# A change to a kernel

A Trainium2 kernel in raw Bass. Each change is traced through the code before it is run; then its result is given, and at the end why.

## The inputs

From the reference program:

~~~python
D_MODEL = 1024
BATCH = 1
SEQ = 256
DEPTH = 2
N_MIXERS = 2
N_A = (DEPTH + 1) // 2
N_B = DEPTH // 2
EPS = 1e-6
A_HEADS = 4
A_DQK = D_MODEL // 8
A_DV = D_MODEL // 4
A_CHUNK = 64
A_TOK = 2 * A_HEADS * A_DQK + 2 * A_HEADS * A_DV + 2 * A_HEADS
B_HEADS = 16
B_KV_HEADS = 2
B_GROUP = B_HEADS // B_KV_HEADS
B_HD = D_MODEL // 16
B_WINDOW = 128
B_BLOCK = 128
B_TOK = (B_HEADS + 2 * B_KV_HEADS) * B_HD
ROT_DIM = B_HD // 4
ROPE_THETA = 500000.0
N_MEM = 256
M_HEADS = 4
M_HD = D_MODEL // 8
M_Q = M_HEADS * M_HD
A_IN = A_TOK + M_Q
B_IN = B_TOK + M_Q
A_OUT = A_HEADS * A_DV + M_Q
B_OUT = B_HEADS * B_HD + M_Q
D_FF = 256 * ((8 * D_MODEL // 3 + 255) // 256)
DEPTH_2 = 1
CHUNK = 64
SSD_EXPAND = 2
SSD_INNER = SSD_EXPAND * D_MODEL
SSD_HEAD_DIM = 64
SSD_HEADS = SSD_INNER // SSD_HEAD_DIM
SSD_GROUPS = 4
SSD_HPG = SSD_HEADS // SSD_GROUPS
SSD_STATE = 128
SSD_CONV = 4
SSD_XBC = SSD_INNER + 2 * SSD_GROUPS * SSD_STATE
SCONV_DIM = D_MODEL
SCONV_K = 3
def setup_inputs(seed=0):
    out = dict(first_inputs(seed))
    for name, value in second_inputs(seed + 1).items():
        if name != "x":
            out[name + "_2"] = value
    return out
def setup_inputs(seed=0):
    import zlib
    import numpy as np
    out = dict(_drawn_inputs(seed))
    spreads = {}
    factors = {'mem_norm_g': 8.0,
     'ffn2_norm_g': 2.892,
     'xa_q_norm_g': 8.0,
     'xa_k_norm_g': 8.0,
     'a_h_norm_g': 3.782,
     'b_q_norm_g': 8.0,
     'b_k_norm_g': 8.0,
     'b_sinks': 200.0,
     'ssd_conv_b_2': 30.692,
     'norm_mix_w_2': 3.495,
     'd_skip_2': 57.0,
     'ssd_norm_w_2': 41.845,
     'norm_ffn_w_2': 5.353}
    for name, (base, spread) in spreads.items():
        noise = np.random.default_rng([zlib.crc32(name.encode()), seed]).standard_normal(out[name].shape)
        drawn = base * np.exp(spread * noise) if base else spread * noise
        out[name] = __import__('jax').numpy.asarray(drawn.astype(out[name].dtype))
    for name, factor in factors.items():
        out[name] = (out[name] * factor).astype(out[name].dtype)
    return out
~~~

## The kernel

This version passes the check below. Parts that the changes do not touch are left out, as marked.

~~~python
from contextlib import ExitStack
import concourse.bass as bass
import numpy as np
from concourse import mybir
F32 = mybir.dt.float32
F32R = mybir.dt.float32r
I32 = mybir.dt.int32
U16 = mybir.dt.uint16
ALU = mybir.AluOpType
ACT = mybir.ActivationFunctionType
AXX = mybir.AxisListType.X
P = 128
T = 256
D = 1024
DT = D // P
FF = 2816
NI = FF // 256
RING = 3
UNIT = 2048
EPS = 1e-6
NEG = -1e30
A_HD, M_HD, B_HD = 128, 128, 64
A_TOK, A_GATES = 3080, 3072
B_TOK = 1280
# ... lines 25 to 30 stand in the diff
    def __call__(self, step):
        self.n += 1
        assert step not in self.found, step
        self.found[step] = self.n
        return 1
    def at(self, step):
        return self.known[step] if self.known else 1
def plan_units():
    first, opens = {}, []
# ... lines 40 to 46 stand in the diff
    add("mixa_out", "d" * (A_OUT // 256))
    add("ffn1", ffn)
    add("ffn2", ffn)
    add("mixb", "d" * 7)
# ... lines 51 to 65 left out
def build(nc, a, out, known=None):
    U, OPENS = plan_units()
# ... lines 68 to 70 left out
    vec, act_, pe_, pool_, root_ = (counts[e] for e in ("vec", "act", "pe", "pool", "root"))
    with ExitStack() as ctx:
        def sb(name, shape, dt=F32):
            return ctx.enter_context(nc.sbuf_tensor(name, shape, dt))
        def sem(name):
            return ctx.enter_context(nc.semaphore(name))
        w_raw = sb("w_raw", [P, RING, UNIT])
        w_hi = sb("w_hi", [P, RING, UNIT], F32R)
        w_lo = sb("w_lo", [P, RING, UNIT], F32R)
# ... lines 80 to 89 stand in the diff
        ident = sb("ident", [P, P])
        ones = sb("ones", [P, P])
        cols = sb("cols", [P, 3, P])
        mask = sb("mask", [P, 384])
# ... lines 94 to 98 left out
        gain_qk = sb("gain_qk", [P, 2])
        rope = band[:, 384:416].rearrange("p (k t) -> p k t", k=2)
        turn_q, turn_k = (band[:, 416 + 64 * k:480 + 64 * k].rearrange("p (k t d) -> p k t d", k=2, t=2) for k in range(2))
        gain_bq, gain_bk = band[:, 544:608], band[:, 608:672]
# ... lines 103 to 113 stand in the diff
        pos = KB(39, 1).bitcast(I32)[:, 0:2]
        sq_out = tiles(KB(0, 8), D)
        gate_s, h_s = tiles(KB(8, 2)), tiles(KB(10, 2))
# ... lines 117 to 129 left out
        w_split = sem("w_split")
        w_used = sem("w_used")
# ... lines 132 to 137 left out
        a_stored, nm_landed = (sem(n) for n in ("a_stored", "nm_landed"))
        rows_stored = sem("rows_stored")
        rows_landed = [sem(f"rows_landed{k}") for k in range(2)]
        acc_ready = sem("acc_ready")
        turned = sem("turned")
        fin_loaded = sem("fin_loaded")
        x_new = sem("x_new")
        xh_ready, xl_ready = sem("xh_ready"), sem("xl_ready")
# ... lines 146 to 151 stand in the diff
            v = w.rearrange("(k p) c -> p k c", p=P)[:, :, bass.ds(c, 256)]
# ... lines 153 to 162 left out
        def gu_src(f, half, i):
            gate, up, at, _ = FFNS[f]
            rows_ = slice(512 * half, 512 * half + 512)
            return tuple(w[rows_, :].rearrange("(k p) c -> p k c", p=P)[:, :, bass.ds(i * 256 + o, 256)] for w, o in ((gate, 0), (up, at)))
        def down_src(f, i):
            return d_src(FFNS[f][3], i * 256)
# ... lines 169 to 197 left out
        PHASES = [("mem", "mem", None), ("ffn0", "ffn0", None), ("mixa", "mix0", 0.5), ("ffn1", "ffn1", 1.0),
# ... lines 199 to 203 left out
        norm_of = {p[0]: (n, p[1], p[2]) for n, p in enumerate(PHASES)}
# ... lines 205 to 207 left out
        def quarters(n):
            return QUARTERS if n < len(PHASES) - 1 else ((0, 0), (0, 1), (1, 0), (1, 1))
        def quarter(tt, half):
            return ps[:, 2 * half + tt, :]
        def turn_bank(n, k):
            name = PHASES[n][0]
            if n < 2:
                return k // 2
            if name.startswith("ffn"):
                return 6 + k // 2 % 2
            return (4 + (U[{"ssd": "dt"}.get(name, name)] + 2) % RING, STAT)[k // 2 % 2]
        def block_of(n, k):
            if n == 0:
                return ps[:, (0, 1, 2, 3, 6, STAT, 0, 1)[k], (k // 6) * T:(k // 6) * T + T]
            return ps[:, turn_bank(n, k), (k % 2) * T:(k % 2) * T + T]
        def normed_of(n):
            return (xg_hi, xg_lo) if n else (y_hi, y_lo)
        nth = {int(p[0][3:]): k for k, p in enumerate(q for q in PHASES if q[0].startswith("ffn"))}
        a_q, a_k = tiles(KB(0, 4)), tiles(KB(4, 4))
        a_nm, a_v = tiles(KB(8, 4)), tiles(KB(16, 8), D)
        a_e, a_s = tiles(KB(24, 6), 384), tiles(KB(30, 6), 384)
# ... lines 229 to 234 stand in the diff
        u_col = small[:, 0:8]
        GA = [4 + (U["mixa"] + k) % RING for k in range(3)]
        MA = min(GA[2], GA[0])
        PAIRS = ((GA[1], STAT), (GA[2], GA[0]))
        xq_a, xq_arows, xsq_arows = tiles(KB(44, 4)), tiles(KB(36, 4), 512), tiles(KB(40, 4), 512)
        p_a, pt_a = tiles(KB(0, 8)), tiles(KB(8, 8))
# ... lines 241 to 274 left out
        s_gate = {("ga", tt): KB(16 + 4 * tt, 4) for tt in range(2)}
        s_gate.update({("gb", tt): g.rearrange("p a b -> p (a b)") for tt, g in enumerate((s_in, s_cv))})
        s_br = tiles(KB(32, 4), 512)
        s_merged = tiles(KB(36, 8), D)
        r_half = sb("r_half", [P, 2])
        def gate_bank(g, tt):
            return (4 + (U["ga"] + tt) % RING) if g == 0 else (2, 4 + (U["ga"] + 2) % RING)[tt]
        A_BANK = ((0, 3), (1, 2))
        B_BANK = tuple(tuple(4 + (U["sproj"] - k) % RING if k else 7 for k in ks) for ks in ((3, 2), (1, 0)))
        ssd_small = sb("ssd_small", [P, 274])
        dt_bias, a_log = ssd_small[0:32, 0:1], ssd_small[0:32, 1:2]
        d_col, d_all = ssd_small[:, 2:18], ssd_small[:, 18:50]
        dt_col = ssd_small[:, 50:114]
        bias_col = ssd_small[:, 114:210]
        rise_col = ssd_small[:, 210:274].rearrange("p (b h) -> p h b", b=2)
        GB = [4 + (U["mixb"] + k) % RING for k in range(3)]
        Q_BANKS = ((GB[0], GB[1]), (GB[2], STAT))
        TURNS = [(kind, 4 * b + h) for kind, b in (("T", 0), ("S", 2), ("T", 1), ("S", 3), ("T", 2), ("T", 3)) for h in range(4)]
        BANK = {("S", h): (0, 1, 2, 3, GB[0], GB[1], 2, 3)[h] for h in range(8)}
        BANK.update({step: GB[i % 3] for i, step in enumerate(TURNS)})
        def query_r(b):
            return b_r[:, :, 4 * b:4 * b + 4]
        def half(b, h):
# ... lines 298 to 311 left out
        GATED_AT = {12: (0,), 14: (1,), 15: (2,), 17: (3,), 20: (4, 5), 21: (6, 7)}
        SQUARED_AT = {13: (0,), 15: (1,), 16: (2,), 18: (3,), 21: (4, 5), 22: (6, 7)}
        def conv_tile(c):
            return 16 + 2 * c if c < 4 else 2 * (c - 4)
        def bank(u):
            return 4 + u % RING
        def wide(ap, n=2):
            return ap.unsqueeze(1).broadcast_to([ap.shape[0], n, ap.shape[1]])
        A_rows = nc.dram_tensor("ssd_decay_rows", (32, T), F32).ap()
        a_spread = nc.dram_tensor("mixer_rows", (4, T), F32).ap()
        block = ctx.enter_context(nc.Block())
        def mem_quarter(eng, q):
            c = slice(256 * q, 256 * q + 256)
            eng.dma_start(memin[:, :, c], a["mem"][0].rearrange("(k p) d -> p k d", p=P)[:, :, c]).then_inc(mem_loaded[q], 16)
        def key_piece(eng, j):
            dst = w_raw[:, j // 4, 512 * (j % 4):512 * (j % 4) + 512]
            eng.dma_start(dst, a["mem_w_kv"][P * j:P * j + P, 0:512]).then_inc(piece_landed[j // 4, j % 4], 16)
        @block.sync
        def _(sp):
            def load(u, src, i=0, split_cols=False):
                if isinstance(i, int) and u + 6 * i >= NU:
                    return
                if u >= RING:
                    sp.wait_ge(w_split, u - RING + 1 + 6 * i)
                raw = w_raw[:, u % RING, :]
                width = UNIT // len(src)
                for j, part in enumerate(src):
                    if split_cols:
                        dst = raw.rearrange("p (k c) -> p k c", k=4)[:, :, 256 * j:256 * j + 256]
                    else:
                        dst = raw[:, width * j:width * j + width].rearrange("p (k c) -> p k c", k=part.shape[1])
                    sp.dma_start(dst, part).then_inc(piece_landed[u, j] if u < 2 else w_landed[u % RING], 16)
            def load_gates(u, w):
                sp.wait_ge(w_split, u - RING + 1)
                raw = w_raw[:, u % RING, :].rearrange("p (k c) -> p k c", c=256)
                v = w.rearrange("(k p) c -> p k c", p=P)
                sp.dma_start(raw[:, :, 0:32], v[:, :, A_GATES:A_GATES + 32]).then_inc(w_landed[u % RING], 16)
                sp.dma_start(raw[:, :, 32:256], v[:, :, A_GATES + 4:A_GATES + 228]).then_inc(w_landed[u % RING], 16)
# ... lines 350 to 356 stand in the diff
                gate_up(0, 0)
                gate_up(1, 0)
# ... lines 359 to 371 stand in the diff
                sp.wait_ge(pool_done, pool_.at("rows 0"))
                for at, ap, n, tile in vec_rows[2:]:
                    w = ap.shape[1]
                    for c in range(0, P, w):
                        sp.dma_start(rows[at:at + n, tile, c:c + w], ap).then_inc(loaded, 16)
                for j in range(2):
                    sp.dma_start(gate_bias[:, j:j + 1], a["a_gate_b"][0][4 * j:4 * j + 4].unsqueeze(1)).then_inc(loaded, 16)
# ... lines 379 to 396 left out
            def mixa():
# ... lines 398 to 413 left out
            def mixb():
# ... lines 415 to 422 left out
            def ssd():
# ... lines 424 to 472 left out
        def _(pool):
# ... lines 474 to 491 left out
            def mixb():
# ... lines 493 to 496 left out
            def mixa():
# ... lines 498 to 508 left out
            def ssd():
# ... lines 510 to 522 left out
            def ffn(f):
                base = (NI - 1) * nth[f]
                def cut(i):
                    for tt in range(2):
                        pool.wait_ge(ffn_h, 2 * (NI * nth[f] + i) + tt + 1)
                        pool.tensor_copy(h_words[:, :, tt::2], h_s[:, tt].bitcast(U16).rearrange("p (b c w) -> p w b c", w=2, c=P)).then_inc(ffn_cut, 1)
                def join(i):
# ... lines 530 to 541 stand in the diff
                elif name in ("mixa", "mixb", "ssd"):
                    {"mixa": mixa, "mixb": mixb, "ssd": ssd}[name]()
        @block.scalar
        def _(act):
            roots = [0]
            def round_(u, i=0):
                if isinstance(i, int) and u + 6 * i >= NU:
                    return
                act.wait_ge(w_landed[u % RING], 32 * (u // RING + (u % RING == 2)) + 64 * i)
                if u >= RING:
                    act.wait_ge(w_used, u - RING + 1 + 6 * i)
                act.activation(w_hi[:, u % RING, :], w_raw[:, u % RING, :], ACT.Copy).then_inc(w_rounded, 1)
# ... lines 554 to 601 left out
            def ffn(f, n, gain):
# ... lines 603 to 605 left out
                else:
# ... lines 607 to 614 left out
                    for j in range(2):
                        act.wait_ge(pe_done, pe_.at("M kT"))
                        act.activation(mem_k[:, 2 * j:2 * j + 2], tiles(ps[:, j, :]), ACT.Copy).then_inc(act_done, act_(f"M kT {j}"))
                if f:
# ... lines 619 to 654 stand in the diff
                def columns(k):
                    act.wait_ge(pe_done, pe_.at(f"M turn {k // 2}"))
                    act.activation(y_hi[:, k], block_of(n, k), ACT.Identity, scale=col(gain, k)).then_inc(xh_ready, 1)
                for j, ks in enumerate(KEY_ORDER):
# ... lines 659 to 666 left out
                for tt in range(2):
                    act.wait_ge(rs_vec, root_.at(f"norm {n}") + 3)
                    act.wait_ge(w_used, u + 2)
                    act.activation(key_rows[:, 512 * tt:512 * tt + 512], ps[:, 4 + tt, :], ACT.Identity,
                                   scale=mem_r[:, tt:tt + 1]).then_inc(act_done, act_(f"M k {tt}"))
# ... lines 672 to 694 left out
            def mixa(n, gain):
# ... lines 696 to 1022 left out
        def _(dve):
            roots = [0]
            def split(u, i=0):
                if isinstance(i, int) and u + 6 * i >= NU:
                    return
                s = u % RING
                dve.wait_ge(w_rounded, u + 1 + 6 * i)
                dve.tensor_tensor(w_lo[:, s, :], w_raw[:, s, :], w_hi[:, s, :].bitcast(F32),
                                  ALU.subtract).then_inc(w_split, 1)
# ... lines 1032 to 1107 left out
            def evac(dst, u, i=0, scale=1.0, r=None, at=None):
                dve.wait_ge(w_used, u + 1 + 6 * i)
                dve.scalar_tensor_tensor(out=dst, in0=tiles(ps[:, bank(u) if at is None else at, :]), scalar=scale, in1=wide(rstd[:, :] if r is None else r),
                                         op0=ALU.mult, op1=ALU.mult).then_inc(drained[u % RING], 1)
            def ffn(f, n, gain, factor):
                u = U[f"ffn{f}"]
                if f:
                    norm(n, gain, factor, u)
# ... lines 1116 to 1163 stand in the diff
                    dve.wait_ge(xh_ready, k + 1)
                    dve.scalar_tensor_tensor(out=y_lo[:, k], in0=block_of(n, k), scalar=col(gain, k), in1=y_hi[:, k].bitcast(F32),
                                             op0=ALU.mult, op1=ALU.subtract).then_inc(xl_ready, 1)
                for j, ks in enumerate(KEY_ORDER):
# ... lines 1168 to 1199 left out
            def rope_angles():
# ... lines 1201 to 1206 left out
                for j, shift in ((1, 0.0), (0, 0.25)):
# ... lines 1208 to 1217 left out
                    src = ang
# ... lines 1219 to 1413 left out
                        dve.tensor_tensor(b_s[:, h % 8], ps[:, BANK["S", h], 0:384], window[:, :], ALU.add).then_inc(vec_done, vec(f"B s {h}"))
# ... lines 1415 to 1635 left out
                            dve.scalar_tensor_tensor(out=s_merged[:, tt, 512 * g:512 * g + 512], in0=s_gate["ga", tt][:, 512 * g:512 * g + 512], scalar=1.0,
                                                     in1=ps[:, A_BANK[g][tt], :], op0=ALU.add, op1=ALU.mult).then_inc(vec_done, vec(f"S am {g} {tt}"))
# ... lines 1638 to 1770 left out
        def _(pe):
            def block_passes(dst, wsl, w_at, xh, xl, start, stop, inc=None):
                s = wsl
                hi, lo = w_hi[:, s, w_at:w_at + P], w_lo[:, s, w_at:w_at + P]
# ... lines 1775 to 1778 left out
            def row_passes(dst, xh, xl, s, at, start, stop, width=512, tile=None):
                hi, lo = w_hi[:, s, at:at + width], w_lo[:, s, at:at + width]
                if tile is not None:
                    pe.wait_ge(xh_ready, tile + 1)
                pe.matmul(dst, xh, hi, start=start, stop=False, skip_group_check=True)
                pe.matmul(dst, xh, lo, start=False, stop=False, skip_group_check=True)
                if tile is not None:
                    pe.wait_ge(xl_ready, tile + 1)
                return pe.matmul(dst, xl, hi, start=False, stop=stop, skip_group_check=True)
            def g_unit(u, i=0, X=None, kt0=0, offs=(0, P), into=None, norm=None, opens=True, ready=None):
                s, b = u % RING, 4 + (u if into is None else into) % RING
                xh, xl = X or (xg_hi, xg_lo)
                pe.wait_ge(w_split, u + 1 + 6 * i)
                if opens and fills[u] > 1:
                    pe.wait_ge(drained[s], fills[u] - 1 + 2 * i)
                order = [(n, off, k) for n, off in enumerate(offs) for k in range(8)]
                if norm is not None:
# ... lines 1796 to 1810 left out
            def norm_pair(u, norm):
# ... lines 1812 to 1823 left out
                for h in range(2):
                    ks = range(4 * h, 4 * h + 4)
# ... lines 1826 to 1863 left out
            def gate_up(u, half_, it=0, norm=None, first=None):
                s = u % RING
                pe.wait_ge(w_split, u + 1 + 6 * it)
                for tt in range(2):
                    if first is not None:
                        pe.wait_ge(ffn_h, first + tt)
                    for k in range(4):
                        kt = 4 * half_ + k
                        tok = slice(tt * P, tt * P + P)
                        last = row_passes(ps[:, 4 + tt, :], xg_hi[:, kt, tok], xg_lo[:, kt, tok], s, 512 * k, kt == 0, kt == 7,
                                          tile=8 * norm + kt if norm is not None and tt == 0 else None)
                    if half_ and tt == 0:
                        last.then_inc(ffn_gu, 1)
                    if norm is not None and norm > 1 and half_ == 0 and tt == 0:
                        turn(norm, 2)
                        turn(norm, 3)
                last.then_inc(w_used, 1)
# ... lines 1881 to 1890 left out
            def d_unit(u, it=0, Y=None, y0=0, start=False, norm=None, hidden=None):
                s = u % RING
                yh, yl = Y or (y_hi, y_lo)
                pe.wait_ge(w_split, u + 1 + 6 * it)
                for j, (tt, h) in enumerate(quarters(norm or 0)):
                    tok = slice(tt * P, tt * P + P)
                    if j == 3 and norm == len(PHASES) - 1:
                        pe.wait_ge(vec_done, vec.at("F partial"))
                        for c, dst in ((0, quarter(tt, h)[:, 0:256]), (256, ps[:, STAT, 0:256])):
                            for k in range(2):
                                last = row_passes(dst, yh[:, y0 + k, tok], yl[:, y0 + k, tok], s, k * D + 512 * h + c,
                                                  c == 256 and k == 0, k == 1, width=256)
                            if c == 0:
                                last.then_inc(acc_ready, 1)
                        continue
                    for k in range(2):
                        last = row_passes(quarter(tt, h), yh[:, y0 + k, tok], yl[:, y0 + k, tok], s, k * D + 512 * h,
                                          start and k == 0, k == 1)
                    if norm is not None and j < 3:
                        last.then_inc(acc_ready, 1)
                    if norm is not None and norm < len(PHASES) - 1 and j in (1, 2):
                        turn(norm, j - 1)
                    if hidden and j == 1:
                        hidden()
                last.then_inc(w_used, 1)
# ... lines 1916 to 1928 left out
            def ffn(f, n):
# ... lines 1930 to 1942 left out
                def hidden(i):
                    pe.wait_ge(ffn_h, 2 * (NI * nth[f] + i) + 2)
                    for fb in range(2):
# ... lines 1946 to 1974 stand in the diff
                    if j:
                        row_unit(u + 3, (6, 7), (y_hi, y_lo), 4, False, True)
                    else:
                        for k in range(4):
                            if k < 2:
                                pe.wait_ge(vec_done, vec.at(f"split half {u + 2}"))
# ... lines 1981 to 2385 left out
    half = B_HD // 8
# ... lines 2387 to 2401 left out
~~~

## The check

Each version is built for the chip and then run in the instruction-level simulator with its race detector on. The run must end, and the outputs must be finite and agree with the reference within bounds. A version can fail by a data race, a semaphore race, a deadlock, NaN or inf, wrong values, a read of memory that it has not written, or a refusal by the build. The simulator fills memory that was never written with NaN and refuses most reads of bytes that still belong to an earlier tile.

## Change 1, to the kernel above

~~~diff
--- before.py
+++ after.py
@@ -25,6 +25,13 @@
 A_OUT = 1536
 SSD_XBC, SSD_DT, SSD_SB, SSD_SC, SSD_SX, SSD_GA, SSD_GB = 2048, 5120, 5152, 6176, 7200, 8224, 9248
 SETS = {"lnexp": "natural_log_exp_and_others", "silu": "silu_and_others", "exp": "exp_and_others"}
+PAIR = 7
+def gate_at(i, half):
+    if i < PAIR + 2:
+        return half if i == 0 else 3 * PAIR + 1 if i == PAIR + 1 else 3 * i - 1 + half
+    return 3 * i - (3 if i == PAIR + 2 else 2) + half
+def down_at(i):
+    return 3 * i + (4 if i < PAIR - 1 else 5 if i < PAIR + 1 else 3)
 class Count:
     def __init__(self, known):
         self.n, self.known, self.found = 0, known, {}
@@ -40,7 +47,7 @@
     def add(name, pattern):
         first[name] = len(opens)
         opens.extend(c == "g" for c in pattern)
-    ffn = "d" * (3 * NI)
+    ffn = "d" * (3 * NI - 1)
     add("mem", "dddd")
     add("ffn0", ffn)
     add("mixa", "ggggg" + "d" * 10)
@@ -80,10 +87,11 @@
         x = sb("x", [P, 2, D])
         xg_hi = sb("xg_hi", [P, DT, T], F32R)
         xg_lo = sb("xg_lo", [P, DT, T], F32R)
+        y_at = nc.sbuf_base
         y_hi = sb("y_hi", [P, 16, T], F32R)
         y_lo = sb("y_lo", [P, 16, T], F32R)
-        rstd = sb("rstd", [P, T])
-        r2 = sb("r2", [P, T])
+        row_r = sb("row_r", [P, 2, T])
+        rstd, r2 = row_r[:, 0], row_r[:, 1]
         norms = sb("norms", [P, 12])
         mem_r = sb("mem_r", [P, 2])
         ssq, rn_v, rn_y, rn_t, rcol = norms[:, 0:4], norms[:, 4:6], norms[:, 6:8], norms[:, 8:10], norms[:, 10:12]
@@ -103,11 +111,16 @@
         small = sb("small", [P, 64])
         mem_k = sb("mem_k", [P, 4, T])
         mem_v = sb("mem_v", [P, 2, 512])
+        scr_at = nc.sbuf_base
         scr = sb("scr", [P, 14336])
+        y_raw = nc.alloc_sbuf_tensor_at("y_raw", [P, 32, T], F32, offset=y_at)
+        scr_r = nc.alloc_sbuf_tensor_at("scr_r", [P, 14336], F32R, offset=scr_at)
         ps = ctx.enter_context(nc.psum_tensor("ps", [P, 8, 512], F32))
         STAT = 7
         def KB(at, size):
             return scr[:, int(at * 256):int((at + size) * 256)]
+        def KBR(at, size):
+            return scr_r[:, int(at * 256):int((at + size) * 256)]
         def tiles(ap, n=T):
             return ap.rearrange("p (k t) -> p k t", t=n)
         rows, early = tiles(KB(12, 1.5), P), KB(13.5, 0.5)[0:24]
@@ -146,6 +159,7 @@
         squared, stat_done = sem("squared"), sem("stat_done")
         rs_vec, rs_act = sem("rs_vec"), sem("rs_act")
         ffn_gu, ffn_silu, ffn_h, ffn_ht, ffn_hh, ffn_hl = (sem(n) for n in ("ffn_gu", "ffn_silu", "ffn_h", "ffn_ht", "ffn_hh", "ffn_hl"))
+        t_landed = [sem(f"t_landed{k}") for k in range(4)]
         ffn_cut, ffn_back, ffn_joined = (sem(n) for n in ("ffn_cut", "ffn_back", "ffn_joined"))
         vec_done, act_done, pe_done, pool_done = (sem(n) for n in ("vec_done", "act_done", "pe_done", "pool_done"))
         def g_src(w, c):
@@ -229,6 +243,16 @@
         a_o = tiles(KB(36, 8), D)
         a_den = KB(24, 1)
         a_rows = tiles(KB(48, 8))
+        flat = "p k t -> p (k t)"
+        t_lo = [y_hi[:, 4:12].rearrange(flat), y_lo[:, 4:12].rearrange(flat), KBR(0, 8), KBR(24, 8)]
+        t_raw = [y_raw[:, 4:12].rearrange(flat), y_raw[:, 20:28].rearrange(flat), KB(0, 8), KB(24, 8)]
+        t_hi = [KBR(at, 8) for at in (32, 32, 40, 40)]
+        T1, T3, T2, T4 = range(4)
+        x_sum = tiles(KB(40, 8))
+        s_raw, s_lo = tiles(KB(48, 8), 512), tiles(KBR(48, 8), 512)
+        s_hi = [y[:, at:at + 2].rearrange(flat) for y in (y_hi, y_lo) for at in (12, 14)]
+        snap = [KB(22, 2), KB(12, 2), KB(14, 2), row_r.rearrange("p k t -> p (k t)")]
+        M1, U2, U3, M5 = range(4)
         GI, GF, GL, LOGF, CUM, GU, GM, GE = range(8)
         a_h = tiles(KB(24, 8), D)
         a_squares = tiles(KB(44, 8))
@@ -350,7 +374,13 @@
             def ffn(f):
                 u = U[f"ffn{f}"]
                 def gate_up(half, i):
-                    load(u + (3 * i - 1 if i else 0) + half, gu_src(f, half, i), split_cols=True)
+                    load(u + gate_at(i, half), gu_src(f, half, i), split_cols=True)
+                def down(i):
+                    load(u + down_at(i), down_src(f, i))
+                def block(k, half):
+                    j, part = half, gu_src(f, *((0, PAIR), (0, PAIR + 1), (1, PAIR + 1), (1, PAIR))[k])[half]
+                    dst = t_raw[k].rearrange("p (k c) -> p k c", k=4)[:, :, 256 * j:256 * j + 256]
+                    sp.dma_start(dst, part).then_inc(t_landed[k], 16)
                 def turn_back(i):
                     sp.wait_ge(ffn_cut, 2 * ((NI - 1) * nth[f] + i) + 2)
                     sp.dma_start_transpose(out=h_back, in_=h_sent).then_inc(ffn_back, 16)
@@ -359,13 +389,36 @@
                 gate_up(0, 1)
                 if f == 0:
                     small_inputs()
-                for i in range(1, NI):
+                for i in range(1, PAIR):
                     gate_up(1, i)
-                    load(u + 3 * i + 1, down_src(f, i - 1))
+                    down(i - 1)
+                    if i == 1:
+                        sp.wait_ge(w_used, u + 1)
+                    if i < 5:
+                        block(i - 1, 0)
+                    gate_up(0, i + 1)
+                    turn_back(i - 1)
+                    if i < 5:
+                        block(i - 1, 1)
+                gate_up(1, PAIR)
+                gate_up(1, PAIR + 1)
+                down(PAIR - 1)
+                turn_back(PAIR - 1)
+                gate_up(0, PAIR + 2)
+                gate_up(1, PAIR + 2)
+                down(PAIR)
+                down(PAIR + 1)
+                turn_back(PAIR)
+                if PAIR + 3 < NI:
+                    gate_up(0, PAIR + 3)
+                turn_back(PAIR + 1)
+                for i in range(PAIR + 3, NI):
+                    gate_up(1, i)
+                    down(i - 1)
                     if i < NI - 1:
                         gate_up(0, i + 1)
                     turn_back(i - 1)
-                load(u + 3 * NI - 1, down_src(f, NI - 1))
+                down(NI - 1)
                 if f == 4:
                     sp.dma_start(fin_gain, a["final_norm_w_2"].partition_broadcast(P)).then_inc(fin_loaded, 16)
             def small_inputs():
@@ -530,12 +583,31 @@
                     pool.wait_ge(ffn_back, 16 * (base + i + 1))
                     pool.tensor_copy(KB(20, 2).bitcast(U16).rearrange("p (b t w) -> p w b t", w=2, t=P),
                                      h_back.rearrange("p (w b) t -> p w b t", w=2)).then_inc(ffn_joined, 1)
+                def x_sums():
+                    pool.wait_ge(xl_ready, 8 * (norm_of[f"ffn{f}"][0] + 1))
+                    for k in range(0, 8, 2):
+                        pool.tensor_tensor(x_sum[:, k:k + 2], xg_hi[:, k:k + 2].bitcast(F32), xg_lo[:, k:k + 2].bitcast(F32),
+                                           ALU.add).then_inc(pool_done, pool_(f"X {f} {k}"))
+                def s_sums():
+                    a11, a12, a21, a22 = (x_sum[:, 4 * h:4 * h + 4, P * tt:P * tt + P] for tt in range(2) for h in range(2))
+                    s1, s2, s3, s4 = (tiles(s_raw[:, j], P) for j in range(4))
+                    pool.wait_ge(pool_done, pool_.at(f"X {f} 6"))
+                    pool.tensor_tensor(s1, a21, a22, ALU.add).then_inc(pool_done, pool_(f"S1 {f}"))
+                    pool.tensor_tensor(s3, a11, a21, ALU.subtract).then_inc(pool_done, pool_(f"S3 {f}"))
+                    pool.wait_ge(pool_done, pool_.at(f"S1 {f}"))
+                    pool.tensor_tensor(s2, s1, a11, ALU.subtract).then_inc(pool_done, pool_(f"S2 {f}"))
+                    pool.wait_ge(pool_done, pool_.at(f"S2 {f}"))
+                    pool.tensor_tensor(s4, a12, s2, ALU.subtract).then_inc(pool_done, pool_(f"S4 {f}"))
                 cut(0)
                 join(0)
                 for i in range(1, NI - 1):
                     cut(i)
                     pool.wait_ge(ffn_hl, NI * nth[f] + i)
                     join(i)
+                    if i == 1:
+                        x_sums()
+                    if i == 2:
+                        s_sums()
             for name, _, _ in PHASES[:-1]:
                 if name.startswith("ffn"):
                     ffn(int(name[3:]))
@@ -619,36 +691,92 @@
                     root(rn_y, rn_v)
                     act.preload_act_table_set(SETS["silu"])
                 act.wait_ge(rs_vec, root_.at(f"norm {n}") + 3)
-                def silu(g, i, tt, it=0):
-                    if tt == 0:
-                        act.wait_ge(ffn_gu, NI * nth[f] + i + 1)
-                    else:
-                        act.wait_ge(w_used, g + 2 + 6 * it)
-                    act.activation(gate_s[:, tt], ps[:, 4 + tt, 0:256], ACT.Silu, scale=rcol[:, tt:tt + 1]).then_inc(ffn_silu, 1)
+                def silu(i, tt, src=None):
+                    if src is None:
+                        if tt == 0:
+                            act.wait_ge(ffn_gu, (NI - 2) * nth[f] + (i + 1 if i < PAIR else i - 1))
+                        else:
+                            act.wait_ge(w_used, u + gate_at(i, 1) + 1)
+                    if i and i + NI * nth[f]:
+                        act.wait_ge(ffn_h, 2 * (NI * nth[f] + i - 1) + tt + 1)
+                    act.activation(gate_s[:, tt], ps[:, 4 + tt, 0:256] if src is None else src[:, 0:256], ACT.Silu, scale=rcol[:, tt:tt + 1]).then_inc(ffn_silu, 1)
                 def hidden_high(i, p):
                     act.wait_ge(ffn_joined, (NI - 1) * nth[f] + i + 1)
                     act.activation(y_hi[:, 2 * p:2 * p + 2], h_t, ACT.Copy).then_inc(ffn_hh, 1)
-                def step(g, i, p, it=0, last=False):
-                    round_(g + 2, it)
-                    hidden_high(i - 1, 1 - p)
-                    round_(g + 3, it)
+                def step(i, last=False):
+                    v = u + gate_at(i, 0)
+                    round_(v + 2)
+                    hidden_high(i - 1, (i - 1) % 2)
+                    if i == 4:
+                        t_high(T1, f"T1 {f}")
+                    if i == 5:
+                        s_high()
+                    round_(v + 3)
                     for tt in range(2):
-                        silu(g, i, tt, it)
-                    round_(g + 4, it)
+                        silu(i, tt)
+                    if i == 5:
+                        t_high(T2, f"T2 {f}")
+                    round_(v + 4)
                     if last:
                         act.wait_ge(ffn_ht, nth[f] + 1)
-                        act.activation(y_hi[:, 2 * p:2 * p + 2], tiles(ps[:, 6, :]), ACT.Copy).then_inc(ffn_hh, 1)
-                silu(u, 0, 0)
+                        act.activation(y_hi[:, 2 * (i % 2):2 * (i % 2) + 2], tiles(ps[:, 6, :]), ACT.Copy).then_inc(ffn_hh, 1)
+                def t_high(k, made):
+                    act.wait_ge(vec_done, vec.at(made))
+                    if k == T2:
+                        act.wait_ge(pool_done, pool_.at(f"S4 {f}"))
+                    act.activation(t_hi[k], t_raw[k], ACT.Copy).then_inc(act_done, act_(f"T hi {f} {k}"))
+                def s_high():
+                    act.wait_ge(pool_done, pool_.at(f"S4 {f}"))
+                    for j in range(4):
+                        act.activation(s_hi[j], s_raw[:, j], ACT.Copy).then_inc(act_done, act_(f"S hi {f} {j}"))
+                def taken(k, bank_):
+                    act.activation(snap[k], ps[:, bank_, :], ACT.Copy).then_inc(act_done, act_(f"snap {f} {k}"))
+                def pair():
+                    n = u + gate_at(PAIR, 0)
+                    round_(n + 2)
+                    act.wait_ge(w_used, n + 1)
+                    taken(M1, 6)
+                    act.wait_ge(pe_done, pe_.at(f"M5 {f}"))
+                    t_high(T3, f"T3 {f}")
+                    taken(M5, 7)
+                    act.wait_ge(pe_done, pe_.at(f"M6 {f}"))
+                    taken(U2, 6)
+                    t_high(T4, f"T4 {f}")
+                    hidden_high(PAIR - 1, (PAIR - 1) % 2)
+                    round_(n + 3)
+                    round_(n + 4)
+                    act.wait_ge(vec_done, vec.at(f"C11 {f}"))
+                    silu(PAIR, 0, snap[M1])
+                    round_(n + 5)
+                    act.wait_ge(pe_done, pe_.at(f"M7 {f}"))
+                    taken(U3, 6)
+                    act.wait_ge(vec_done, vec.at(f"C21 {f}"))
+                    silu(PAIR, 1, snap[U3])
+                    silu(PAIR + 1, 0, snap[U2])
+                    silu(PAIR + 1, 1, snap[M5])
+                    i = PAIR + 2
+                    round_(n + 6)
+                    hidden_high(i - 2, i % 2)
+                    round_(n + 7)
+                    for tt in range(2):
+                        silu(i, tt)
+                    hidden_high(i - 1, (i - 1) % 2)
+                    round_(n + 8)
+                    round_(n + 9)
+                silu(0, 0)
                 round_(u + 3)
-                silu(u, 0, 1)
-                step(u + 2, 1, 1)
-                step(u + 5, 2, 0)
+                silu(0, 1)
+                step(1)
+                step(2)
                 if f == 1:
                     act.wait_ge(vec_done, vec.at("sine 0"))
                     for j in range(2):
                         act.activation(rope[:, j], rope[:, j], ACT.Sin).then_inc(act_done, act_(f"rope {j}"))
-                for i in range(3, NI):
-                    step(u + 3 * i - 1, i, i % 2, last=i == NI - 1)
+                for i in range(3, PAIR):
+                    step(i)
+                pair()
+                for i in range(PAIR + 3, NI):
+                    step(i, last=i == NI - 1)
             def mem(n, gain):
                 u = U["mem"]
                 act.wait_ge(vec_done, vec.at("mem gain"))
@@ -1116,48 +1244,112 @@
                 token_root(n)
                 if f == 0:
                     split(u + 2)
-                def product(i):
-                    for tt in range(2):
-                        dve.wait_ge(ffn_silu, 2 * (NI * nth[f] + i) + tt + 1)
-                        dve.scalar_tensor_tensor(out=h_s[:, tt], in0=ps[:, 4 + tt, 256:512], scalar=rcol[:, tt:tt + 1], in1=gate_s[:, tt],
-                                                 op0=ALU.mult, op1=ALU.mult).then_inc(ffn_h, 1)
+                def product(i, tt, src=None):
+                    dve.wait_ge(ffn_silu, 2 * (NI * nth[f] + i) + tt + 1)
+                    if i > PAIR:
+                        dve.wait_ge(ffn_cut, 2 * ((NI - 1) * nth[f] + i - 1) + tt + 1)
+                    dve.scalar_tensor_tensor(out=h_s[:, tt], in0=ps[:, 4 + tt, 256:512] if src is None else src[:, 256:512], scalar=rcol[:, tt:tt + 1],
+                                             in1=gate_s[:, tt], op0=ALU.mult, op1=ALU.mult).then_inc(ffn_h, 1)
                 def hidden_low(i, p, h=None):
                     dve.wait_ge(ffn_hh, NI * nth[f] + i + 1)
                     dve.tensor_tensor(y_lo[:, 2 * p:2 * p + 2], h_t if h is None else h, y_hi[:, 2 * p:2 * p + 2].bitcast(F32),
                                       ALU.subtract).then_inc(ffn_hl, 1)
                 extra = rope_angles() if f == 1 else iter(())
-                def step(g, i, p, it=0, more=False, last=False):
-                    split(g + 2, it)
+                def step(i, more=False, last=False):
+                    v, p = u + gate_at(i, 0), i % 2
+                    split(v + 2)
                     hidden_low(i - 1, 1 - p)
                     if more:
                         next(extra, None)
-                    split(g + 3, it)
-                    product(i)
+                    if i == 3:
+                        t_sum(T1, T3, T1, "T1")
+                    if i == 4:
+                        t_sum(T3, T2, T3, "T3")
+                    if i == 5:
+                        t_sum(T4, T4, T2, "T4")
+                    if i == 6:
+                        t_low(T2)
+                    split(v + 3)
+                    for tt in range(2):
+                        product(i, tt)
                     if more:
                         next(extra, None)
                     if last:
                         hidden_low(i, p, tiles(ps[:, 6, :]))
-                    split(g + 4, it)
+                    if i == 4:
+                        t_sum(T2, T2, T1, "T2")
+                    if i == 5:
+                        t_low(T1)
+                    if i == 6:
+                        s_low_()
+                    split(v + 4)
                     if more:
                         next(extra, None)
-                product(0)
+                def t_sum(out, first, second, name):
+                    for k in (first, second):
+                        dve.wait_ge(t_landed[k], 32 * (nth[f] + 1))
+                    if name != "T1":
+                        dve.wait_ge(vec_done, vec.at({"T3": f"T1 {f}", "T2": f"T3 {f}", "T4": f"T2 {f}"}[name]))
+                    dve.tensor_tensor(t_raw[out], t_raw[first], t_raw[second],
+                                      ALU.subtract).then_inc(vec_done, vec(f"{name} {f}"))
+                def t_low(k):
+                    dve.wait_ge(act_done, act_.at(f"T hi {f} {k}"))
+                    dve.tensor_tensor(t_lo[k], t_raw[k], t_hi[k].bitcast(F32), ALU.subtract).then_inc(vec_done, vec(f"T lo {f} {k}"))
+                def s_low_():
+                    for j in range(4):
+                        dve.wait_ge(act_done, act_.at(f"S hi {f} {j}"))
+                        dve.tensor_tensor(s_lo[:, j], s_raw[:, j], s_hi[j].bitcast(F32), ALU.subtract).then_inc(vec_done, vec(f"S lo {f} {j}"))
+                def pair():
+                    n = u + gate_at(PAIR, 0)
+                    split(n + 2)
+                    t_low(T3)
+                    t_low(T4)
+                    dve.wait_ge(w_used, n + 2)
+                    dve.wait_ge(act_done, act_.at(f"snap {f} {M1}"))
+                    dve.tensor_tensor(snap[M1], ps[:, 4, :], snap[M1], ALU.add).then_inc(vec_done, vec(f"C11 {f}"))
+                    hidden_low(PAIR - 1, (PAIR - 1) % 2)
+                    split(n + 3)
+                    product(PAIR, 0, snap[M1])
+                    dve.wait_ge(w_used, n + 3)
+                    dve.wait_ge(act_done, act_.at(f"snap {f} {U2}"))
+                    dve.tensor_tensor(snap[U2], ps[:, 7, :], snap[U2], ALU.add).then_inc(vec_done, vec(f"C12 {f}"))
+                    split(n + 4)
+                    dve.wait_ge(act_done, act_.at(f"snap {f} {U3}"))
+                    dve.tensor_tensor(snap[M5], snap[U3], snap[M5], ALU.add).then_inc(vec_done, vec(f"C22 {f}"))
+                    dve.wait_ge(pe_done, pe_.at(f"M4 {f}"))
+                    dve.wait_ge(vec_done, vec.at(f"C22 {f}"))
+                    dve.tensor_tensor(snap[U3], ps[:, 5, :], snap[U3], ALU.add).then_inc(vec_done, vec(f"C21 {f}"))
+                    product(PAIR, 1, snap[U3])
+                    product(PAIR + 1, 0, snap[U2])
+                    product(PAIR + 1, 1, snap[M5])
+                    split(n + 5)
+                    i = PAIR + 2
+                    split(n + 6)
+                    hidden_low(i - 2, i % 2)
+                    split(n + 7)
+                    for tt in range(2):
+                        product(i, tt)
+                    hidden_low(i - 1, (i - 1) % 2)
+                    split(n + 8)
+                    split(n + 9)
+                product(0, 0)
+                product(0, 1)
                 split(u + 3)
-                step(u + 2, 1, 1, more=f == 1)
+                step(1, more=f == 1)
                 if f == 0:
                     dve.wait_ge(pe_done, pe_.at("vectors"))
                     dve.tensor_copy(cols[:, 0, N_EARLY:], ps[:, STAT, N_EARLY:P]).then_inc(vec_done, vec("cols 0"))
                     dve.tensor_copy(cols[:, 1:, :], ps[:, STAT, P:3 * P].rearrange("p (a b) -> p a b", a=2)).then_inc(vec_done, vec("cols"))
                     dve.wait_ge(vec_done, vec.at("cols"))
                     gains()
-                step(u + 5, 2, 0, more=True)
+                step(2, more=True)
                 for _ in extra:
                     pass
-                bodies = (NI - 3) // 2
-                with dve.Fori(0, bodies - 1) as b:
-                    step(u + 8, 2 * b + 3, 1, b)
-                    step(u + 11, 2 * b + 4, 0, b)
-                step(u + 8 + 6 * (bodies - 1), NI - 2, 1)
-                step(u + 11 + 6 * (bodies - 1), NI - 1, 0, last=True)
+                for i in range(3, PAIR):
+                    step(i)
+                pair()
+                for i in range(PAIR + 3, NI):
+                    step(i, last=i == NI - 1)
             def mem(n, gain, factor):
                 u = U["mem"]
                 def columns(k):
@@ -1946,29 +2138,60 @@
                         for tt in range(2):
                             last = pe.transpose(ps[:, 6, fb * T + tt * P:fb * T + tt * P + P], h_s[:, tt, fb * P:fb * P + P], ident[:, :])
                     last.then_inc(ffn_ht, 1)
-                def down(v, i, p, it=0, **kw):
+                def down(i, **kw):
                     pe.wait_ge(ffn_hl, NI * nth[f] + i + 1)
-                    d_unit(v, it, y0=2 * p, **kw)
+                    d_unit(u + down_at(i), y0=2 * (i % 2), **kw)
                 def taken(i):
                     return 2 * (NI * nth[f] + i) + 1
-                for i in (1, 2):
-                    gate_up(u + 3 * i - 1, 0, first=taken(i - 1))
-                    gate_up(u + 3 * i, 1)
+                def block(bank_, xh, xl, hi, lo, start):
+                    for k in range(4):
+                        c = slice(512 * k, 512 * k + 512)
+                        pe.matmul(ps[:, bank_, :], xh[:, k], hi[:, c], start=start and k == 0, stop=False, skip_group_check=True)
+                        pe.matmul(ps[:, bank_, :], xh[:, k], lo[:, c], start=False, stop=False, skip_group_check=True)
+                        last = pe.matmul(ps[:, bank_, :], xl[:, k], hi[:, c], start=False, stop=k == 3, skip_group_check=True)
+                    return last
+                def weights(v):
+                    pe.wait_ge(w_split, v + 1)
+                    return w_hi[:, v % RING], w_lo[:, v % RING]
+                def x_block(tt, half_):
+                    return tuple(x_[:, 4 * half_:4 * half_ + 4, P * tt:P * tt + P] for x_ in (xg_hi, xg_lo))
+                def t_block(k):
+                    pe.wait_ge(vec_done, vec.at(f"T lo {f} {k}"))
+                    return t_hi[k], t_lo[k]
+                def s_block(j):
+                    pe.wait_ge(vec_done, vec.at(f"S lo {f} {j}"))
+                    return tiles(s_hi[j], P), tiles(s_lo[:, j], P)
+                def pair():
+                    n = u + gate_at(PAIR, 0)
+                    block(6, *x_block(0, 0), *weights(n), True).then_inc(w_used, 1)
+                    block(7, *s_block(0), *t_block(T1), True).then_inc(pe_done, pe_(f"M5 {f}"))
+                    pe.wait_ge(act_done, act_.at(f"snap {f} {M1}"))
+                    block(6, *s_block(1), *t_block(T2), False).then_inc(pe_done, pe_(f"M6 {f}"))
+                    pe.wait_ge(ffn_h, taken(PAIR - 1) + 1)
+                    block(4, *x_block(0, 1), *weights(n + 1), True).then_inc(w_used, 1)
+                    pe.wait_ge(act_done, act_.at(f"snap {f} {M5}"))
+                    block(7, *s_block(3), *weights(n + 2), False).then_inc(w_used, 1)
+                    pe.wait_ge(act_done, act_.at(f"snap {f} {U2}"))
+                    block(6, *s_block(2), *t_block(T3), False).then_inc(pe_done, pe_(f"M7 {f}"))
+                    block(5, *x_block(1, 1), *t_block(T4), True).then_inc(pe_done, pe_(f"M4 {f}"))
+                    down(PAIR - 1)
+                    pe.wait_ge(vec_done, vec.at(f"C21 {f}"))
+                    gates(PAIR + 2)
+                    down(PAIR)
+                    down(PAIR + 1)
+                def gates(i, first=None):
+                    gate_up(u + gate_at(i, 0), 0, first=first)
+                    gate_up(u + gate_at(i, 1), 1)
+                for i in range(1, PAIR):
+                    gates(i, taken(i - 1))
                     if f == 0 and i == 1:
                         pe.wait_ge(act_done, act_.at("M kT 1"))
-                    down(u + 3 * i + 1, i - 1, (i - 1) % 2, start=i == 1)
-                bodies = (NI - 3) // 2
-                with pe.Fori(0, bodies - 1) as b:
-                    for j in range(2):
-                        gate_up(u + 8 + 3 * j, 0, b, first=taken(2 * b + 2 + j))
-                        gate_up(u + 9 + 3 * j, 1, b)
-                        down(u + 10 + 3 * j, 2 * b + 2 + j, j, b)
-                v = u + 6 * (bodies - 1)
-                for j in range(2):
-                    gate_up(v + 8 + 3 * j, 0, first=taken(NI - 3 + j))
-                    gate_up(v + 9 + 3 * j, 1)
-                    down(v + 10 + 3 * j, NI - 3 + j, j, hidden=(lambda: hidden(NI - 1)) if j else None)
-                down(u + 3 * NI - 1, NI - 1, 0, norm=n + 1)
+                    down(i - 1, start=i == 1)
+                pair()
+                for i in range(PAIR + 3, NI):
+                    gates(i, taken(i - 1))
+                    down(i - 1, hidden=(lambda: hidden(NI - 1)) if i == NI - 1 else None)
+                down(NI - 1, norm=n + 1)
             def mem(n):
                 u = U["mem"]
                 def value_unit(j):
~~~

### Trace

1. Hunks in order.
- New `gate_at`, `down_at` and `PAIR = 7` give unit numbers inside an ffn.
- `ffn` pattern shrinks from 33 to 32 units (`3 * NI - 1`, NI = 11).
- `row_r` holds rstd/r2. `y_raw` and `scr_r` alias y_hi/y_lo and scr.
- `KBR`, `t_landed[4]`, t_lo/t_raw/t_hi, x_sum, s_raw/s_lo/s_hi and snap are added.
- SP gets `down`, `block` and a new load sequence.
- Pool gets x_sums and s_sums.
- ACT gets a per-trip `step`, t_high, s_high, taken and pair.
- DVE gets t_sum, t_low, s_low_ and pair, and loses its Fori.
- PE gets block and pair on banks 4 to 7, and loses its Fori.

2. Unit numbering, by hand. `gate_at`: i=0 gives 0,1; i=1 gives 2,3; i=6 gives 17,18; i=7 gives 20,21; i=8 gives 3*7+1 = 22 (one unit); i=9 gives 3*9-3 = 24,25; i=10 gives 28,29.
`down_at`: i=0..5 gives 4,7,10,13,16,19; i=6 gives 23; i=7 gives 26; i=8 gives 27; i=9 gives 30; i=10 gives 3*10+3 = 33.
Numbers used up to 30 are each used once. The phase owns 0..31. Number 31 has no user, and 33 lies past the phase. This is to be followed after the pair.

3. T blocks. SP trip i=1 waits `w_used, u + 1` and loads T1; trips 2, 3 and 4 load T3, T2 and T4. Each block is two DMAs of 16 on its own semaphore, and `t_sum` waits `32 * (nth[f] + 1)`, the full count. Could DVE at i=4 wait on a block that itself waits on DVE? T2's second half follows turn_back(2), which needs cut 2, made from product(2). No cycle there.

4. Sharing of t_hi: T1 and T3 use KB 32..40, T2 and T4 use KB 40..48. T3 high comes after `pe_.at("M5")`, which has read T1; T4 high comes after "M6", which has read T2. T2 high overwrites x_sum at KB 40, and the wait on "S4" covers Pool's last read of it. Scratch ends at KB 56 = 14336 floats, where s_raw ends. In-place s_lo is written only after all "S hi" of that j.

5. The pair on PE, n = u+20. M1 goes to bank 6 with start, w_used n+1. ACT copies bank 6 after that count, and PE waits `snap M1` before M6 adds to bank 6. M5 goes to bank 7; ACT copies it, and PE waits `snap M5` before adding the next product. Bank 4 waits `ffn_h` for product(6,1), which also covers bank 5. `gates(PAIR + 2)` waits C21, which DVE issues after C11, and C21 reads bank 5. C12 reads bank 7 after w_used n+3. None of these pairs is left unordered.

6. Does the pair block? round_(n+3) needs n+1 and round_(n+4) needs n+2; PE supplies both without needing later rounding, as its blocks at `weights(n)` and `weights(n + 1)` need no split later than n+1. SP issues loads 26 and 27 before turn_back(7); load 27 needs w_split u+25, i.e. unit 24 = n+4. DVE issues split(n+4) before product(7,1), so turn_back(7) is reached. product(8,0) waits cut of i=7, which Pool does before its join. DVE reaches split(n+6) before hidden_low(7), and SP's load of 28 (w_split u+26) is satisfied. The pair drains.

7. Silu counts: `(NI - 2) * nth[f] + i - 1` gives 8 for i=9 and 9 for i=10 at nth 0. gate_up increments ffn_gu for i=0..6, 9, 10, nine in all, in agreement. The overwrite of h_s by product(7,0) follows hidden_low(6), which comes after joined 6 and hence cut 6.

8. Tail of ffn0. mem has four units, so u = 4 and the local numbers become: gate 10 at 32,33; down 9 at 34; the final rounding slot 35; mixa begins at 36. SP trip i=10: `gate_up(1, i)` loads 33, `down(9)` loads 34, turn_back(9), then `down(NI - 1)` calls load(u+33 = 37, ...). It waits w_split >= 35 (37-3+1), meaning units through 34 are split, and fills slot 37 % 3 = 1, incrementing w_landed[1]. No SP line loads unit 35, which belongs to slot 2.

9. ACT `step(10)`: v = u+28 = 32. round_(34), hidden_high(9), then `round_(v + 3)` = round_(35). It waits w_landed[2] >= 32*(35//3 + 1) = 384. Does slot 2 reach 384 some other way? Its loads are units 2, 5, ..., 32, eleven of them. Only pieces with u < 2 go to piece_landed, so at 32 each this gives 352. The constant 384 is exactly twelve loads of slot 2, so unit 35's load is required.

10. Could a later load fill the gap? The next unit of slot 2 is 38, in mixa. `load` waits w_split >= 38-3+1 = 36, and so does `load_gates`. w_split reaches 36 only after DVE splits unit 35, and `split(v + 3)` waits w_rounded >= 36, which needs ACT's blocked round_(35). The mixa body of SP is left out, but these two printed loaders both carry that wait. The cycle is SP → DVE → ACT → SP.

11. PE side. gates(10) on 32,33 can run, and down(9) needs ffn_hl of 9, which can arrive. `down(NI - 1)` waits w_split >= 38 for unit 37, three beyond the 35 attained. The silu(10) calls stand after round_(35) in ACT's program, so product(10), `hidden(NI - 1)` and ffn_ht also never come. PE in fact stops inside down(9) at hidden's `ffn_h` wait. Nothing else feeds w_landed[2].

12. Correction to a detail of step 8: load 37 does pass, since w_split can reach 35 through `split(v + 2)` = split(34). It only fills slot 1; it does not help slot 2.

13. Weighing. The buffer reuse in the pair appears ordered by printed waits. The missing unit u+31, caused by `down_at(10)` giving 33, is certain on every schedule and is met at the end of ffn0, before any output. The forecast is a hang with ACT waiting for w_landed[2], DVE for w_rounded and PE for ffn_h.

Verdict before the run: it deadlocks (chance of passing: 3 in 100).

### Result

The version failed with a data race.

~~~text
RaceCondition: Single-core race (core 0)
WRITE(w_raw) without proper synchronization with prior op WRITE(w_raw) that updates w_landed1 to 368, but this WRITE only waited on w_landed1 >= 352. Both are SDMA packets (numbered per (queue, engine) ring, over the whole run, in the order their producers registered them): prior is packets on HWDGE queue of SP (qSPDynamicHW) engines 0,1,2,3,4,5,6,7,8,9,10,11,12,13,14,15 (#117 on engine 0); current is packets on HWDGE queue of SP (qSPDynamicHW) engines 0,1,2,3,4,5,6,7,8,9,10,11,12,13,14,15 (#121 on engine 0): same ring (engine 0), but no packet from #117 up to (not including) #121 carries DMB  [cut]
Prior Instruction I-216 :  SP DMACopy wait:S[w_split]>=35 out=[dt.float32@w_raw_set+2048:[[6144, 128], [1, 1024]]] in=[dt.float32@in_ffn1_w_out_dram_set+2621440:[[1024, 128], [1, 1024]]] queue=qSPDynamicHW mode=Copy oob_is_err=True cce_op=AluOpType.bypass single_packet=False ant_dge_precooked=True  update:S[w_landed1]+=16
Current Instruction I-222 :  SP DMACopy wait:S[w_split]>=35 out=[dt.float32@w_raw_set+2048:[[6144, 128], [256, 4], [1, 256]]] in=[dt.float32@in_a_w_in_dram_set:[[3592, 128], [459776, 4], [1, 256]]] queue=qSPDynamicHW mode=Copy oob_is_err=True cce_op=AluOpType.bypass single_packet=False ant_dge_precooked=True  update:S[w_landed1]+=16
~~~

## Trying a fix

Step 8 found it: `down_at(10)` gives 33, so I-216, the last down load, fills slot 1 as unit 37 behind `w_split` 35. I-222 is mixa's own unit 37, in that slot behind that count. The last down needs number 31.

~~~diff
--- before.py
+++ after.py
@@ -32,5 +32,5 @@
     return 3 * i - (3 if i == PAIR + 2 else 2) + half
 def down_at(i):
-    return 3 * i + (4 if i < PAIR - 1 else 5 if i < PAIR + 1 else 3)
+    return 3 * i + (4 if i < PAIR - 1 else 5 if i < PAIR + 1 else 3 if i < NI - 1 else 1)
 class Count:
     def __init__(self, known):
~~~

`down_at` now gives 30 for 9 and 31 for 10, so SP and PE use local units 0 to 31 once each, in order, and mixa's units 36 and 37 are loaded by mixa alone. The `w_split` wait then separates the writes to a slot. No count or space changes. The risk is a fault hidden later: mixa starts at unit 36 instead of 37, which turns its banks, and left-out lines use `MA` and `PAIRS`. Chance of passing: 85 in 100.

The patched version failed with a data race.

~~~text
PsumBankConflict: PSUM bank conflict (core 0): PE WRITE(ps) and the earlier Activation READ(ps) both use PSUM bank 5, partitions 0-31, and nothing orders them: the earlier instruction is Activation instruction #189 and engine PE is only synchronized with Activation instructions through #186. Two engines may not access one 2048-byte PSUM bank within the same 32-partition quadrant at the same time, reads included and whether or not their bytes overlap (here partitions 0-127 on Activation and 0-127 on PE): the bank is one single-ported RAM per partition and the hardware does not arbitrate. On trn2 the NEFF runs to completion and NRT reports TRAINIUM_NC_ERROR_TYPE_PSUM_COLLISION (NRT_EXEC_COMPLETED_WITH_ERR, code 1004), a colliding read can return corrupted data and a colliding Activation or DVE write is mostly dropped; measured for every pairing of a PE write, an Activation read or write and a DVE read or write in one block, clean across quadrants and across banks. Order the two with a semaphore wait, or put them on different banks. (neuron-cc's scheduler fences such pairs, in a pass co
~~~

### A second try, on top of the first

The first fault, two unit 37s, is gone; another shows. The message says PE writes bank 5 while Activation #189 reads it, with PE synchronized only through #186. It names no phase and is cut. The printed bank 5 accesses of ffn0 are ordered: M4 waits for product(6,1), and `gates(9)` for C21. The pattern of 32 units moves mixa from 37 to 36, so `GA` turns from 5, 6, 4 to 4, 5, 6. `MA` stays 4, but `GA[2]` and `GA[0]` are now 6 and 4, no neighbours, and bank 5 is `GA[1]`. Likely left-out lines read two banks from `MA`, or free 4 and 5 alone for ffn1. A repair must restore the residue: 33 units, number 28 being a spare which every engine counts.

~~~diff
--- before.py
+++ after.py
@@ -30,7 +30,7 @@
     if i < PAIR + 2:
         return half if i == 0 else 3 * PAIR + 1 if i == PAIR + 1 else 3 * i - 1 + half
-    return 3 * i - (3 if i == PAIR + 2 else 2) + half
+    return 3 * i - (3 if i == PAIR + 2 else 1) + half
 def down_at(i):
-    return 3 * i + (4 if i < PAIR - 1 else 5 if i < PAIR + 1 else 3 if i < NI - 1 else 1)
+    return 3 * i + (4 if i < PAIR - 1 or i == PAIR + 2 else 5 if i < PAIR + 1 else 3 if i == PAIR + 1 else 2)
 class Count:
     def __init__(self, known):
@@ -48,5 +48,5 @@
         first[name] = len(opens)
         opens.extend(c == "g" for c in pattern)
-    ffn = "d" * (3 * NI - 1)
+    ffn = "d" * (3 * NI)
     add("mem", "dddd")
     add("ffn0", ffn)
@@ -410,4 +410,5 @@
                 down(PAIR + 1)
                 turn_back(PAIR)
+                load(u + 3 * PAIR + 7, down_src(f, NI - 1))
                 if PAIR + 3 < NI:
                     gate_up(0, PAIR + 3)
@@ -764,4 +765,5 @@
                     round_(n + 8)
                     round_(n + 9)
+                    round_(n + 10)
                 silu(0, 0)
                 round_(u + 3)
@@ -1333,4 +1335,5 @@
                     split(n + 8)
                     split(n + 9)
+                    split(n + 10)
                 product(0, 0)
                 product(0, 1)
@@ -2180,4 +2183,6 @@
                     down(PAIR)
                     down(PAIR + 1)
+                    pe.wait_ge(w_split, u + 3 * PAIR + 8)
+                    pe.transpose(ps[:, 7, 0:P], ident[:, :], ident[:, :]).then_inc(w_used, 1)
                 def gates(i, first=None):
                     gate_up(u + gate_at(i, 0), 0, first=first)
~~~

Every ffn again has 33 units, so mixa starts at 37 and all later banks are as in the passing kernel. Unit 28 is loaded, rounded, split and counted once; gates(10) take 29 and 30, the last downs 31 and 32. The spare transpose writes bank 7 after C21, hence after C12. `round_(n + 10)` needs down(8), which needs nothing later. The risks are a scratch overlap in a later phase, or that #189 rests on another left-out line. Chance of passing: 74 in 100.

The patched version passed the check.

The pass confirms that 33 units per ffn with no number shared clear both faults; that `MA` is the mechanism was guessed from left-out lines. The patch cures both, but gives up the unit saved: the spare load and transpose do no useful work. "which every engine counts" is too wide: the printed Pool code counts no weight units. "A repair must restore the residue" is too strict: banks or waits made to fit the new start of each phase would also be a repair. The hunks were not tested singly, and the patched version was not run on a chip.

## Why change 1 failed

The rule, from the message and the Trainium skill's DMA page, is that one queue or engine does not order two DMAs' writes; the completion semaphore does. Before the change each unit number had one load, so `load`'s `w_split` wait kept a slot's next write behind the use of its last one.

The second fault has the PSUM page's rule: two engines may not access one bank in the same quadrant at once, whatever bytes they touch. `g_unit` and `GA` take their banks from the unit number modulo `RING`. A phase of 33 units keeps that residue, and 32 turn it, while banks 4, 5 and `STAT` are also named outright. By inference, the order of waits in left-out lines no longer fits the turned banks; the pair that the second message reports lies in no line shown to be it.

A chip would be harmed too: the two writes are unordered there, and by the counts unit 35 is never loaded, so ACT would also wait for ever (not run). The PSUM overlap, where it occurs, can give corrupted reads.

The trace in hindsight. Steps 2 and 8 reached the wrong number, 33. Step 12 is right that load 37 passes and does not help slot 2, but it stopped there: it asked whether the stray load feeds slot 2, never who else writes slot 1 as unit 37. Step 8 had placed mixa's start at 36, so its second unit has that number and the same wait. Step 10 jumped to unit 38, the first one that blocks, over 36 and 37, which SP can issue.

Step 13 then went wrong: it forecast the hang as the failure. The starvation arithmetic holds (384 needed, 352 supplied), but SP issues the colliding load before it stops at 38, so the race is met earlier.

No step visited the bank shift. Step 1 recorded the shorter pattern and step 8 the new start of mixa, but neither took it modulo 3. The first try's forecast named the shift as its risk, and its run failed with a bank conflict; the patched version, with the residue restored, passed.

To carry over. When units of a shared ring are renumbered, check that each number is used exactly once across the phase boundary. For a number past the end, trace the next phase's load of that same number and slot before following the hang that the missing one causes. Then take each later phase's start modulo the ring's size: where it moves, every bank derived from it must be checked against those named outright.
